# A change to a kernel

A Trainium2 kernel in raw Bass. Each change is traced through the code before it is run; then its result is given, and at the end why.

## The inputs

From the reference program:

~~~python
D_MODEL = 1024
BATCH = 1
SEQ = 1024
DEPTH = 1
CHUNK = 64
HEAD_DIM = 64
PLE_DIM = 256
EPS = 1e-6
A_HEADS = 8
A_KV_HEADS = 2
A_GROUP = A_HEADS // A_KV_HEADS
A_WINDOW = 128
A_BAND_CHUNKS = A_WINDOW // CHUNK
A_WIDTH = A_HEADS * HEAD_DIM
A_QKV = (A_HEADS + 2 * A_KV_HEADS) * HEAD_DIM
B_HEADS = 16
B_HEAD_DIM = 64
B_WIDTH = B_HEADS * B_HEAD_DIM
B_GROUPS = 2
B_STATE = 128
B_CONV = 4
B_XBC = B_WIDTH + 2 * B_GROUPS * B_STATE
B_IN = B_WIDTH + B_XBC + B_HEADS
C_HEADS = 8
C_WIDTH = C_HEADS * HEAD_DIM
C_LEFT_CHUNKS = 8
C_BAND_CHUNKS = C_LEFT_CHUNKS + 1
C_REL_FUTURE = CHUNK - 1
C_REL_PAST = 256
C_REL_SIZE = C_REL_FUTURE + C_REL_PAST + 1
C_QKV = 3 * C_WIDTH
MIX_WIDTH = A_WIDTH + B_WIDTH + C_WIDTH
IN_WIDTH = A_QKV + B_IN + C_QKV
PEER_HEADS = 8
PEER_KEYS = 128
PEER_EXPERTS = PEER_KEYS * PEER_KEYS
PEER_KEY_DIM = 256
PEER_TOPK = 16
PEER_TOKEN_BLOCK = 128
kernel_name = "hybrid_stream_swa_ssd_chunkrel_peer"
~~~

The reference program's inputs, by name, type and shape:

~~~text
x: float32 [1, 1024, 1024]
p: float32 [1, 1, 1024, 256]
mix_norm: float32 [1, 1024]
w_in: float32 [1, 1024, 4880]
a_q_norm: float32 [1, 64]
a_k_norm: float32 [1, 64]
a_sinks: float32 [1, 8]
a_out_norm: float32 [1, 512]
b_conv_w: float32 [1, 4, 1536]
b_conv_b: float32 [1, 1536]
b_dt_bias: float32 [1, 16]
b_a_log: float32 [1, 16]
b_d: float32 [1, 16]
b_out_norm: float32 [1, 1024]
c_q_norm: float32 [1, 64]
c_k_norm: float32 [1, 64]
c_rel_bias: float32 [1, 8, 320]
c_out_norm: float32 [1, 512]
w_out: float32 [1, 2048, 1024]
ffn_norm: float32 [1, 1024]
peer_w_query: float32 [1, 1024, 2048]
peer_sub_keys: float32 [1, 8, 2, 128, 128]
peer_u: float32 [1, 16384, 1024]
peer_v: float32 [1, 16384, 1024]
ple_norm: float32 [1, 1024]
ple_w_gate: float32 [1, 1024, 1024]
ple_w_proj: float32 [1, 256, 1024]
~~~

## The kernel

This version passes the check below. Parts that the changes do not touch are left out, as marked.

~~~python
from contextlib import ExitStack
import numpy as np
import concourse.bass as bass
from concourse import mybir
F32 = mybir.dt.float32
U32 = mybir.dt.uint32
ALU = mybir.AluOpType
ACT = mybir.ActivationFunctionType
AX = mybir.AxisListType
P = 128
SEQ, D = 1024, 1024
TILES = SEQ // P
DCH = D // P
CHUNK, HD = 64, 64
# ... lines 15 to 19 left out
B_WIDTH, B_HEADS, B_GROUPS, B_CONV = 1024, 16, 2, 4
B_HALF = B_WIDTH // B_GROUPS
# ... lines 22 to 30 left out
PH, PK, PKD, TOPK = 8, 128, 256, 16
KK = PH * TOPK
GT = 2
GROUPS = TILES // GT
NG = GT * P
RW, UNIT, WCH = 3, 512, 4
RU, RV, Q = 8, 8, 4
# ... lines 38 to 43 left out
PART = 2 * TOPK
SEG_PARTS = 4
# ... lines 46 to 63 left out
    at = [((i + 0.5) / len(steps), n, i) for n, steps in enumerate(lists) for i in range(len(steps))]
# ... lines 65 to 75 left out
    for n, (_, t) in enumerate(c_items(g, half)):
# ... lines 77 to 150 left out
    turned = [[("y_t", "b", t, half) for half in range(2)] for t in tiles_of(g)]
    mixed = [("y_t", which, t, 0) for which in "ac" for t in tiles_of(g)]
# ... lines 153 to 217 left out
    for g, (begin, end) in zip(range(1, GROUPS), FRONT_SPANS):
        steps = front_steps(g) + query_steps(g, range(QUERY_UNITS))
        cost = np.cumsum([PACE.get(st[0], 0.2) for st in steps])
        n, first, last = begin, slot_time(begin), slot_time(end)
# ... lines 222 to 247 left out
class Bank:
    def __init__(self, place, before, waits, begin, done):
        self.place, self.n, self.waits, self.begin, self.done = place, before, waits, begin, done
class BankPlan:
    def __init__(self):
        self.filled, self.copied, self.banks, self.used = {}, {}, {}, {}
        self.last, self.held, self.turn = {}, {}, 0
    def take(self, key, pool, width, copies, counted=True, hold=False):
# ... lines 256 to 260 left out
        begin = self.copied.get(name, 0)
        self.banks[key] = Bank(name, self.filled.get(name, 0), waits, begin, begin + copies)
        self.filled[name] = self.filled.get(name, 0) + counted
        self.copied[name] = begin + copies
# ... lines 265 to 274 left out
def plan_banks():
    plan = BankPlan()
    copies_of = dict(akv=3, aq=2, ck=2, cq=2, cv=1)
    singles = dict(n1_t=1, a_k=GT, a_turn=1, c_turn=1, a_t=1, c_u=1, x=3, z=1, dt=1, b_turn=2, b_cb=2, b_off=1, b_diag=1,
                   b_state=1, y_t=1, n2_t=1, q_t=1, q_s=1, rows=1, w_turn=1, g_p=1, g_t=1)
# ... lines 280 to 284 left out
    for n, step in order:
# ... lines 286 to 304 left out
        elif kind in ("a_s", "c_s"):
# ... lines 306 to 318 left out
        elif kind in ("g_mm", "g_ple") and at[1] == 0:
            plan.take((kind, at[0]), pool, 2, 1, hold=(kind == "g_ple" and at[0] == LAST))
        elif kind in singles:
            t = at[1] if kind == "y_t" else at[0]
            plan.take(step, pool, 1, 4 if kind in ("n1_t", "y_t", "g_t") and by_scalar(kind, t) else singles[kind])
# ... lines 324 to 330 left out
class Trunk:
    def __init__(self, nc, ctx, io):
# ... lines 333 to 336 left out
        self.bank = plan.banks
# ... lines 338 to 342 left out
        self.ps = ctx.enter_context(nc.psum_tensor("ps", [P, 8, 512], F32))
# ... lines 344 to 347 left out
        HB = GT * B_HEADS
# ... lines 349 to 353 left out
        self.mix_gain, self.out_gain, self.ple_gain, self.qk_gain, self.sink, rows, taps, self.conv_bias, wdt = self.const_parts()
        self.rows = rows.rearrange("p (j h) -> p j h", h=B_HEADS)
        self.taps = taps.rearrange("p (c j) -> p c j", j=B_CONV)
        self.wdt = wdt.rearrange("p (c n) -> p c n", n=B_HEADS)
# ... lines 358 to 372 left out
        self.from_start = sb("from_start", [P, HB])
# ... lines 374 to 402 left out
        self.xend = cut(7168, 1024)
# ... lines 404 to 415 left out
        self.y_b = arena(2048, 2048).rearrange("p (t n) -> p t n", n=B_WIDTH)
# ... lines 417 to 465 left out
        self.after = dram("after", (SEQ, D))
        self.cs_rows = dram("cs_rows", (GT * B_HEADS, P))
# ... lines 468 to 482 left out
        self.filled = {p: sem(f"filled_{p}") for p in used}
        self.copied = {p: sem(f"copied_{p}") for p in used}
# ... lines 485 to 514 left out
        at, parts = 0, []
# ... lines 516 to 550 left out
def sync_program(nc, sp, k, io):
    x = io["x"][0]
    rows = lambda ap, t: ap[t * P:(t + 1) * P, :]
    pitch = C_NEAR + P
    every = k.c_bias_all.rearrange("q (h m) -> q h m", h=C_HEADS)
    def filled(key):
        b = k.bank[key]
        sp.wait_ge(k.filled[b.place], b.n + 1)
    def copied(key):
        b = k.bank[key]
        sp.wait_ge(k.copied[b.place], b.done)
# ... lines 562 to 571 left out
    def load_x(t):
        sp.dma_start(k.x_in[:, t % 2, :], rows(x, t)).then_inc(k.x_here[t % 2], 16)
    def load_c_bias(g, i):
        sp.dma_start(k.c_bias[:, i % 2, C_FAR:], k.c_bias_all[:, i * C_NEAR:(i + 1) * C_NEAR]).then_inc(k.bias_in[i % 2], 16)
    def begin():
# ... lines 577 to 597 left out
    def before_out(g):
        copied(("y_t", "b", g * GT + GT - 1, 1))
        for lt in range(GT):
            sp.dma_start(k.h_of(g * GT + lt), rows(x, g * GT + lt)).then_inc(k.h_in[lt], 16)
# ... lines 602 to 604 left out
    def keep_tiles(g):
        for t in filter(through_hbm, tiles_of(g)):
            sp.wait_ge(k.un_full, t + 1)
            sp.dma_start(rows(k.stream, t), k.h_of(t)).then_inc(k.h_out, 16)
# ... lines 609 to 613 left out
    def seg_rows(t):
        sp.wait_ge(k.cs_out, 16)
        src = k.cs_rows[t * B_HEADS:(t + 1) * B_HEADS, :].rearrange("h l -> (h l)").partition_broadcast(P)
        sp.dma_start(k.seg_early[t].rearrange("p b n -> p (b n)"), src).then_inc(k.seg1_in if t else k.seg0_in, 16)
    def stream_in(t):
# ... lines 619 to 623 left out
        sp.dma_start(k.tile_io[:, t % 2, :], rows(k.stream, t)).then_inc(k.tile_here, 16)
# ... lines 625 to 629 left out
    def gate_tile(t):
        if t:
            filled(("g_p", t - 1))
        sp.dma_start(k.p_tok, rows(io["p"][0, 0], t)).then_inc(k.p_in, 16)
        if t < LAST - KEPT:
# ... lines 635 to 637 left out
            sp.dma_start(k.hg[:, t % 2, :], rows(k.after, t)).then_inc(k.hg_in[t % 2], 16)
    def store(t):
        if t < LAST:
            sp.wait_ge(k.g_done, t + 1)
            sp.dma_start(rows(k.out, t), k.sum_of(t)).then_inc(k.stored, 16)
            return
        for half in range(2):
            sp.wait_ge(k.g_done, t + 1 + half)
            sp.dma_start(rows(k.out, t)[:, half_of(half)], k.hg[:, t % 2, half_of(half)]).then_inc(k.stored, 16)
    begin()
    for step in whole_program(LATER["SP"]):
# ... lines 649 to 672 left out
        elif kind == "y_t" and at[0] == "b" and at[1] % GT == GT - 1 and at[2]:
# ... lines 674 to 678 left out
        elif kind == "add" and at[0] < LAST - KEPT:
            sp.wait_ge(k.sum_full, at[0] + 1)
            sp.dma_start(rows(k.after, at[0]), k.tile_io[:, at[0] % 2, :]).then_inc(k.after_out, 16)
# ... lines 682 to 691 left out
def gpsimd_program(nc, pool, k, io):
# ... lines 693 to 715 left out
    def gather_u(n):
# ... lines 717 to 725 left out
        row, here, _ = k.u_slot(n)
        nc.gpsimd.indirect_dma_start(row, None, io["peer_u"][0],
                                     bass.IndirectOffsetOnAxis(ap=k.idx_u[:, t % 2, j:j + 1], axis=0)).then_inc(here, 16)
    def gather_v(n):
        m, r = divmod(n, PART)
        column = r % Q * (PART // Q) + r // Q
        if r == 0:
            b = k.bank["rows", m]
# ... lines 734 to 738 left out
        row, here, _ = k.v_slot(n)
# ... lines 740 to 747 left out
def scalar_program(nc, act, k):
    chain = Chain(act, k.act_link)
    act_fn = nc.scalar.activation
    def filled(key):
        b = k.bank[key]
        act.wait_ge(k.filled[b.place], b.n + 1)
        return b, k.place[b.place], k.copied[b.place]
    def copied(key):
        b = k.bank[key]
        act.wait_ge(k.copied[b.place], b.done)
    def root(mean, width):
        return act_fn(mean, mean, ACT.Sqrt, bias=k.eps[:, 0:1], scale=1.0 / width)
    def n1(g):
# ... lines 761 to 763 left out
        if g == 0:
            chain.link(act_fn(k.ms[:, 0:1], k.eps[:], ACT.Sqrt, bias=k.eps[:, 0:1], scale=1.0))
# ... lines 766 to 770 left out
        for lt in range(GT):
            act.wait_ge(k.n1_rs, GT * g + lt + 1)
            act_fn(k.xn[:, lt, :], k.x_in[:, lt, :], ACT.Copy, scale=k.ms[:, lt:lt + 1]).then_inc(k.xn_full, 1)
    def a_bias(g):
# ... lines 775 to 780 left out
        for i in range(A_HEADS):
            slope = float(np.float32(2.0 ** (-8.0 * (i + 1) / A_HEADS)))
            act_fn(k.a_bias[:, i, :], k.dist[:], ACT.Copy, scale=slope).then_inc(k.a_bias_full, 1)
# ... lines 784 to 788 left out
    def project(g, unit, half):
        if half == 0:
            return
        for lt, t in enumerate(tiles_of(g)):
            _, ps, copied_ = filled(("p", g, unit, lt))
            if unit == "akv":
                squares(g, unit, lt, ps[:, 0:P], P, copied_)
                act_fn(k.kn_a[:, lt, :], ps[:, 0:P], ACT.Copy).then_inc(copied_, 1)
                act_fn(k.v_a[:, t % 3, :], ps[:, P:2 * P], ACT.Copy).then_inc(copied_, 1)
            elif unit == "aq":
                squares(g, unit, lt, ps, UNIT, copied_)
                act_fn(k.qn_a[:, lt].rearrange("p a s d -> p s a d"), ps.rearrange("p (s a d) -> p s a d", s=2, d=HD),
                       ACT.Copy).then_inc(copied_, 1)
            elif unit == "cv":
                act_fn(k.v_c[:, t % 6, :], ps, ACT.Copy).then_inc(copied_, 1)
            elif unit in ("ck", "cq"):
                squares(g, unit, lt, ps, UNIT, copied_)
                act_fn(k.cn[:, "kq".index(unit[1]), lt, :], ps, ACT.Copy).then_inc(copied_, 1)
            else:
                act_fn(k.q[:, lt, :], ps, ACT.Copy).then_inc(copied_, 1)
    def head_roots(g, kind):
        last = k.sq_no[g, "aq" if kind == "a" else kind, GT - 1]
        act.wait_ge(k.sq_sum, last + 1)
        at, n = dict(a=(0, 20), ck=(20, 16), cq=(36, 16))[kind]
        root(k.hm[:, at:at + n], HD).then_inc(k.rooted, 1)
    def gains():
        act.wait_ge(k.qk_ready, 2)
    def a_k(g):
        if g == 0:
            gains()
        _, ps, copied_ = filled(("a_k", g))
        for lt, t in enumerate(tiles_of(g)):
            act_fn(k.kT_a[:, t % 3, :], ps[:, lt * P:(lt + 1) * P], ACT.Copy, scale=k.qk_gain[:, 1:2]).then_inc(copied_, 1)
    def a_turn(t):
        _, ps, copied_ = filled(("a_turn", t))
        lt = t % GT
        act_fn(k.qT_a[:, :, lt * P:(lt + 1) * P], ps.rearrange("p (a n) -> p a n", n=P), ACT.Copy, scale=k.qk_gain[:, 0:1]).then_inc(copied_, 1)
    def c_turn(t, kind):
        _, ps, copied_ = filled(("c_turn", t, kind))
        lt = t % GT
        dst, gain = ((k.kT_c[:, :, t % 6, :], k.qk_gain[:, 3:4]) if kind == "ck" else
                     (k.qT_c[:, :, lt * P:(lt + 1) * P], k.qk_gain[:, 2:3]))
        act_fn(dst, ps.rearrange("p (a n) -> p a n", n=P), ACT.Copy, scale=gain).then_inc(copied_, 1)
    def a_s(t, p):
# ... lines 833 to 835 left out
        for side in range(2):
            i = p + 4 * side
            part = k.a_logits[:, o % 2, side, 0:n]
            act_fn(part, part, ACT.Exp, bias=k.a_neg[:, lt, i:i + 1], scale=-1.0, accum_out=k.a_sum[:, lt, i:i + 1]).then_inc(k.a_p_full, 1)
    def copy_turned(key, no, n):
        _, ps, copied_ = filled(key)
        act_fn((k.pT_a if key[0] == "a_t" else k.pT_c)[:, no % 2, 0:n, :], ps[:, 0:n * P].rearrange("p (k n) -> p k n", n=P), ACT.Copy).then_inc(copied_, 1)
    def a_o(t):
        act.wait_ge(k.se_full, t + 1)
        part = k.a_sink[:, t % GT, :]
        act_fn(part, part, ACT.Exp, scale=-1.0).then_inc(k.se_exp, 1)
    def c_s(g, half, n):
# ... lines 848 to 851 left out
        act_fn(part, part, ACT.Exp, bias=k.c_neg[:, lt, i:i + 1], scale=-1.0, accum_out=k.c_sum[:, lt, i:i + 1]).then_inc(k.c_p_full, 1)
    def x_copy(g, c):
        _, ps, copied_ = filled(("x", g, c))
# ... lines 855 to 861 left out
        act_fn(raw[:, 0:B_CONV - 1], k.hist[:, c, :], ACT.Copy).then_inc(k.raw_full, 1)
        act_fn(raw[:, B_CONV - 1:], ps[:, 0:NG], ACT.Copy).then_inc(copied_, 1)
        act_fn(k.xbc[:, c, :], ps[:, 0:NG], ACT.Identity, scale=k.taps[:, c, B_CONV - 1:B_CONV],
               bias=k.conv_bias[:, c:c + 1]).then_inc(copied_, 1)
        act.wait_ge(k.raw_full, o + 1)
        act_fn(k.hist[:, c, :], ps[:, NG - B_CONV + 1:NG], ACT.Copy).then_inc(copied_, 1)
# ... lines 868 to 870 left out
    def dt_soft(g):
        if g == 0:
            act.wait_ge(k.consts_in, 16)
            act_fn(k.rows[:, 1, :], k.rows[:, 1, :], ACT.Exp).then_inc(k.rows_ready, 1)
        act.wait_ge(k.dt_soft, g + 1)
        chain.link(act_fn(k.soft[:, 1, :], k.soft[:, 1, :], ACT.Exp, scale=-1.0))
        act_fn(k.soft[:, 1, :], k.soft[:, 1, :], ACT.Ln, bias=1.0).then_inc(k.dt_exp, 1)
    def cs(g):
        b, ps, copied_ = filled(("cs", g))
        n = GT * B_HEADS
        act_fn(k.cs[:], ps[:, 0:n], ACT.Copy).then_inc(copied_, 1)
        if g == 0:
            act_fn(k.csT[:], ps[0:n, P:2 * P], ACT.Copy).then_inc(copied_, 1)
        act_fn(k.from_start[:], ps[:, 0:n], ACT.Exp).then_inc(copied_, 1)
# ... lines 885 to 887 left out
    def z(t, u):
        _, ps, copied_ = filled(("z", t, u))
        act_fn(k.z_of(t // GT)[:, t % GT, u * UNIT:(u + 1) * UNIT], ps, ACT.Copy).then_inc(copied_, 1)
    def y_n(g):
# ... lines 892 to 899 left out
        act.wait_ge(k.yn_rs, g + 1)
        for i, part in enumerate(parts):
            act_fn(part, part, ACT.Copy, scale=k.ms[:, 2 + i:3 + i]).then_inc(k.yn_full, 1)
    def b_seg_part(t, i):
        g, lt = divmod(t, GT)
        b, ps, copied_ = filled(("b_seg", t, i))
        if i == 0 and lt == 0:
            act.wait_ge(k.pv_done, k.pv_no["c_v", g, 1, len(c_units(g, 1)) - 1] + 1)
        elif i == 0:
            filled(("b_diag", t - 1, 1))
        heads = B_HEADS // SEG_PARTS
        for j in range(heads):
            hd = i * heads + j
            at = lt * B_HEADS + hd
            last = act_fn(k.seg[:, hd, :], ps[:, j * P:(j + 1) * P], ACT.Relu, bias=k.cs[:, at:at + 1], scale=-1.0)
        last.then_inc(copied_, 1)
        if i == SEG_PARTS - 1:
            act.wait_ge(copied_, b.done)
            act_fn(k.seg, k.seg, ACT.Exp, scale=-1.0).then_inc(k.seg_exp, 1)
    def b_seg(t):
        act.wait_ge(k.seg1_in if t else k.seg0_in, 16)
        lt, seg = t % GT, k.seg_of(t)
        for hd in range(B_HEADS):
            at = lt * B_HEADS + hd
            last = act_fn(seg[:, hd, :], seg[:, hd, :], ACT.Relu, bias=k.cs[:, at:at + 1], scale=-1.0)
# ... lines 925 to 930 stand in the diff
    def z_silu(g):
        for t in tiles_of(g):
            for u in range(2):
                copied(("z", t, u))
        act_fn(k.z_of(g), k.z_of(g), ACT.Silu).then_inc(k.z_full, 1)
    def b_n(t, n):
        act.wait_ge(k.gated, t + n)
        if t >= GT:
            act.wait_ge(k.bn_full, t)
        at = 6 + t % GT
        for i in range(n):
            lt = t % GT + i
            chain.link(act_fn(k.z_of(t // GT)[:, lt, :], k.y_b[:, lt, :], ACT.Square, accum_out=k.ms[:, at + i:at + i + 1]))
        root(k.ms[:, at:at + n], B_WIDTH).then_inc(k.bn_root, 1)
        act.wait_ge(k.bn_rs, norm_no(t) + 1)
        for i in range(n):
            y = k.y_b[:, t % GT + i, :]
            act_fn(y, y, ACT.Copy, scale=k.ms[:, at + i:at + i + 1]).then_inc(k.bn_full, 1)
    def n2(t, n):
        g = t // GT
        for lt in range(t % GT, t % GT + n):
            copied(("o", g, 1, lt))
        for i in range(t, t + n):
            chain.link(act_fn(k.un[:, i % GT, :], k.h_of(i), ACT.Square, accum_out=k.rs[:, i:i + 1]))
        root(k.rs[:, t:t + n], D).then_inc(k.n2_root, 1)
    def hold(t):
        copied(("o", t // GT, 1, 0))
        act.wait_ge(k.after_out, 16 * (t - 1))
        act_fn(k.tile_io[:, t % 2, :], k.h_of(t), ACT.Copy).then_inc(k.tile_held, 1)
    def n2_t(t, half):
        _, ps, copied_ = filled(("n2_t", t, half))
        lt = t % GT
        act_fn(k.uT[:, 4 * half:4 * half + 4, lt * P:(lt + 1) * P], ps.rearrange("p (c n) -> p c n", n=P), ACT.Copy).then_inc(copied_, 1)
    def q_t(t, u):
        _, ps, copied_ = filled(("q_t", t, u))
        act_fn(k.qT[:, t % GT, :], ps, ACT.Copy).then_inc(copied_, 1)
    def q_s(t, u):
        _, ps, copied_ = filled(("q_s", t, u))
        if t >= 2:
            act.wait_ge(k.scores_taken, (t - 2) * PH + 2 * u + 2)
        act_fn(k.scores[:, t % 2, 2 * u:2 * u + 2, :], ps.rearrange("p (h n) -> p h n", h=2), ACT.Copy).then_inc(copied_, 1)
# ... lines 972 to 980 left out
    def w_turn(m):
        _, ps, copied_ = filled(("w_turn", m))
        act_fn(k.wT[:], ps[:, 0:PART], ACT.Copy).then_inc(copied_, 1)
    def rows_of_values(m):
        _, ps, copied_ = filled(("rows", m))
        if m >= 2:
            _, here, count = k.v_slot((m - 1) * PART - 1)
            act.wait_ge(here, count)
        act_fn(k.idx_v[:, m % 2, :], ps[:, 0:PART], ACT.Copy).then_inc(copied_, 1)
    def copy_scaled(key, dst, gains):
        _, ps, copied_ = filled(key)
        for c in range(4):
            act_fn(dst[:, c, :], ps[:, c * P:(c + 1) * P], ACT.Copy, scale=gains[:, c:c + 1]).then_inc(copied_, 1)
    def n1_t(t, half):
        four = slice(4 * half, 4 * half + 4)
        copy_scaled(("n1_t", t, half), k.uT[:, four, t % GT * P:(t % GT + 1) * P], k.mix_gain[:, four])
    def y_t(which, t, half):
        at = dict(a=0, b=4 + 4 * half, c=12)[which]
        copy_scaled(("y_t", which, t, half), k.yT[:, at:at + 4, t % GT * P:(t % GT + 1) * P], k.out_gain[:, at:at + 4])
    def g_t(t, half):
        four = slice(4 * half, 4 * half + 4)
        copy_scaled(("g_t", t, half), k.fT[:, four, :], k.ple_gain[:, four])
    spread = k.spread[:, 32:].rearrange("k (b c q m) -> k b c q m", b=2, c=EDGE, q=Q)
    def spread_weights(b):
# ... lines 1005 to 1009 left out
        for s in range(Q):
            own = slice(s * PART, (s + 1) * PART)
            src = k.wT[own, :].rearrange("k (q c) -> k c q", q=Q)[:, b % 2 * EDGE:(b % 2 + 1) * EDGE, :]
            act_fn(spread[own, b % 2, :, :, s], src, ACT.Copy).then_inc(k.spread_full, 1)
# ... lines 1014 to 1022 left out
        chain.link(act_fn(k.g_square, k.sum_of(t), ACT.Square, accum_out=k.g_ms[:, 0:1]))
        root(k.g_ms[:, 0:1], D).then_inc(k.g_root, 1)
    def g_p(t):
        _, ps, copied_ = filled(("g_p", t))
        act_fn(k.p_T, ps[:, 0:PLE].rearrange("p (c n) -> p c n", n=P), ACT.Copy).then_inc(copied_, 1)
    def g_sig(t):
        b, ps, copied_ = filled(("g_mm", t))
# ... lines 1030 to 1032 left out
        if t < LAST:
            act_fn(k.gate, ps, ACT.Sigmoid, scale=k.g_ms[:, 0:1]).then_inc(copied_, 1)
            return
        for half in range(2):
            act.wait_ge(k.filled[b.place], b.n + 1 + half)
            act_fn(k.gate[:, half_of(half)], ps[:, half_of(half)], ACT.Sigmoid, scale=k.g_ms[:, 0:1]).then_inc(copied_, 1)
    act.wait_ge(k.consts_made, 6)
    for step in whole_program(LATER["ACT"]):
# ... lines 1041 to 1051 left out
            a_turn(*at)
        elif kind == "c_turn":
            c_turn(*at)
        elif kind == "a_s":
            a_s(*at)
        elif kind == "a_t":
            copy_turned(step, k.pv_no["a_v", at[0], at[1]], 2 * min(at[0] + 1, 2))
        elif kind == "a_o":
            a_o(*at)
        elif kind == "c_s":
            c_s(*at)
        elif kind == "c_u":
            copy_turned(step, k.pv_no["c_v", at[0], at[1], at[2]], len(c_units(at[0], at[1])[at[2]]))
        elif kind == "x":
            x_copy(*at)
        elif kind == "x_silu":
            x_silu(*at)
        elif kind == "dt_soft":
            dt_soft(*at)
        elif kind == "cs":
            cs(*at)
        elif kind == "z":
            z(*at)
        elif kind == "y_n":
# ... lines 1076 to 1081 stand in the diff
            z_silu(*at)
        elif kind == "b_n":
            b_n(*at)
        elif kind == "n2":
            n2(*at)
        elif kind == "n2_t":
            n2_t(*at)
        elif kind == "hold":
            hold(*at)
        elif kind == "q_t":
            q_t(*at)
        elif kind == "q_s":
            q_s(*at)
        elif kind == "g_exp":
            g_exp(*at)
        elif kind == "gelu":
            gelu(*at)
        elif kind == "n1_t" and by_scalar("n1_t", at[0]):
            n1_t(*at)
        elif kind == "y_t" and by_scalar("y_t", at[1]):
            y_t(*at)
        elif kind == "g_t" and by_scalar("g_t", at[0]):
            g_t(*at)
        elif kind == "rows":
# ... lines 1106 to 1116 left out
def vector_program(nc, dve, k):
    chain = Chain(dve, k.dve_link)
    tt, ts, stt = nc.vector.tensor_tensor, nc.vector.tensor_scalar, nc.vector.scalar_tensor_tensor
    heads = lambda ap, d=HD: ap.rearrange("p (h d) -> p h d", d=d)
    spread_heads = lambda ap, n: ap.unsqueeze(2).broadcast_to([P, n, HD])
    by_tile = lambda ap: ap.rearrange("p (t h) -> p t h", h=B_HEADS)
    row_of = lambda j: k.rows[:, j:j + 1, :].broadcast_to([P, GT, B_HEADS])
    def filled(key):
        b = k.bank[key]
        dve.wait_ge(k.filled[b.place], b.n + 1)
        return b, k.place[b.place], k.copied[b.place]
    def copied(key):
        b = k.bank[key]
        dve.wait_ge(k.copied[b.place], b.done)
    def make_c_bias():
# ... lines 1132 to 1134 left out
        chain.link(ts(k.ext[:, 0:far], k.head_row[:, REL_SIZE - 1:REL_SIZE].broadcast_to([C_HEADS, far]), 1.0, None, ALU.mult))
        rest = C_NEAR + P - far - REL_SIZE
        chain.link(ts(k.ext[:, far + REL_SIZE:], k.head_row[:, 0:1].broadcast_to([C_HEADS, rest]), 1.0, None, ALU.mult))
        ts(k.ext, k.ext, k.head_row[:, REL_SIZE - 1:REL_SIZE], -1.0, ALU.subtract, ALU.mult).then_inc(k.ext_made, 1)
    def make_a_bias():
        dve.wait_ge(k.a_dist, 1)
        other = k.cand.rearrange("p a b -> p (a b)")
        chain.link(ts(other, k.dist[:], -1.0, None, ALU.mult))
        chain.link(tt(k.dist[:], k.dist[:], other, ALU.max))
# ... lines 1144 to 1147 left out
    def scale_gains():
        dve.wait_ge(k.consts_in, 16)
        for j in (0, 2):
            ts(k.qk_gain[:, j:j + 1], k.qk_gain[:, j:j + 1], -HD ** -0.5, None, ALU.mult).then_inc(k.qk_ready, 1)
        ts(k.sink, k.sink, -1.0, None, ALU.mult).then_inc(k.sink_turned, 1)
# ... lines 1153 to 1155 left out
    def n1_t(t, half):
        if t == 0 and half == 0:
            dve.wait_ge(k.consts_in, 16)
        _, ps, copied_ = filled(("n1_t", t, half))
        lt = t % GT
        tt(k.uT[:, 4 * half:4 * half + 4, lt * P:(lt + 1) * P], ps.rearrange("p (c n) -> p c n", n=P),
           k.mix_gain[:, 4 * half:4 * half + 4].unsqueeze(2).broadcast_to([P, 4, P]), ALU.mult).then_inc(copied_, 1)
    def square_sums(g, unit):
        for lt in range(GT):
            b = k.bank["p", g, unit, lt]
            at, n = dict(akv=(lt * 10 + 8, 2), aq=(lt * 10, 8), ck=(20 + lt * 8, 8), cq=(36 + lt * 8, 8))[unit]
            dve.wait_ge(k.copied[b.place], b.begin + 1)
            o = k.sq_no[g, unit, lt]
            nc.vector.tensor_reduce(k.hm[:, at:at + n], heads(k.sq[:, o % 2, 0:n * HD]), axis=AX.X, op=ALU.add).then_inc(k.sq_sum, 1)
    def head_roots(g, kind):
        dve.wait_ge(k.rooted, k.root_no["root", g, kind] + 1)
        at, n = dict(a=(0, 20), ck=(20, 16), cq=(36, 16))[kind]
        chain.link(nc.vector.reciprocal(k.hm[:, at:at + n], k.hm[:, at:at + n]))
        for lt in range(GT):
            if kind == "a":
                for unit in ("akv", "aq"):
                    copied(("p", g, unit, lt))
                part = k.kn_a[:, lt, :].rearrange("p (h d) -> p h d", d=HD)
                tt(part, part, spread_heads(k.hm[:, lt * 10 + 8:lt * 10 + 10], 2), ALU.mult).then_inc(k.hn_full, 1)
                part = k.qn_a[:, lt].rearrange("p a s d -> p s a d")
                scale = k.hm[:, lt * 10:lt * 10 + 8].rearrange("p (s a) -> p s a", s=2).unsqueeze(3).broadcast_to([P, 2, 4, HD])
                tt(part, part, scale, ALU.mult).then_inc(k.hn_full, 1)
            else:
                copied(("p", g, kind, lt))
                part = heads(k.cn[:, "kq".index(kind[1]), lt, :])
                tt(part, part, spread_heads(k.hm[:, at + lt * 8:at + lt * 8 + 8], 8), ALU.mult).then_inc(k.hn_full, 1)
    def a_s(t, p):
        _, ps, copied_ = filled(("a_s", t, p))
# ... lines 1189 to 1195 left out
        for side in range(2):
            i = p + 4 * side
            nc.vector.tensor_tensor_reduce(
                out=k.a_logits[:, o % 2, side, 0:n], in0=ps[:, side * 512:side * 512 + n], in1=k.a_bias[:, i, 2 * P - n:],
                scale=1.0, scalar=k.sink[:, i:i + 1], op0=ALU.add, op1=ALU.min, accum_out=k.a_neg[:, lt, i:i + 1]).then_inc(copied_, 1)
    def a_o(t):
# ... lines 1202 to 1204 left out
        tt(k.a_sink[:, lt, :], k.sink[:], k.a_neg[:, lt, :], ALU.subtract).then_inc(k.se_full, 1)
# ... lines 1206 to 1208 left out
        chain.link(tt(total, total, k.a_sink[:, lt, :], ALU.add))
# ... lines 1210 to 1212 left out
        tt(heads(k.y_a[:, lt, :]), heads(k.place[b.place]), spread_heads(total, A_HEADS), ALU.mult).then_inc(k.copied[b.place], 1)
# ... lines 1214 to 1218 left out
    def c_s(g, half, no):
        _, ps, copied_ = filled(("c_s", g, half, no))
# ... lines 1221 to 1225 left out
        nc.vector.tensor_tensor_reduce(
            out=k.c_logits[:, o % 2, 0:n], in0=ps[:, 0:n], in1=k.c_bias[:, i % 2, C_KEYS - n:], scale=1.0, scalar=-NEG,
            op0=ALU.add, op1=ALU.min, accum_out=k.c_neg[:, lt, i:i + 1]).then_inc(copied_, 1)
    def c_o(g, half):
# ... lines 1230 to 1234 left out
        for lt in range(GT):
            ins = tt(heads(k.y_c[:, lt, half * 256:(half + 1) * 256]), heads(k.place[b.place][:, lt * 256:(lt + 1) * 256]),
                     spread_heads(k.c_sum[:, lt, half * 4:half * 4 + 4], 4), ALU.mult)
            ins.then_inc(k.copied[b.place], 1)
    def x_conv(g, c):
# ... lines 1240 to 1242 left out
        for j in range(B_CONV - 1):
            ins = stt(a, k.raw[:, c % 2, j:j + NG], k.taps[:, c, j:j + 1], a, ALU.mult, ALU.add)
# ... lines 1245 to 1247 left out
    def dt(g):
        _, ps, copied_ = filled(("dt", g))
        if g == 0:
            dve.wait_ge(k.consts_in, 16)
        tt(by_tile(k.soft[:, 0, :]), by_tile(ps[:, 0:GT * B_HEADS]), row_of(0), ALU.add).then_inc(copied_, 1)
    def dt_soft(g):
        copied(("dt", g))
        chain.link(ts(k.soft[:, 2, :], k.soft[:, 0, :], 0.0, None, ALU.max))
        stt(k.soft[:, 1, :], k.soft[:, 2, :], 2.0, k.soft[:, 0, :], ALU.mult, ALU.subtract).then_inc(k.dt_soft, 1)
        dve.wait_ge(k.dt_exp, g + 1)
        tt(k.dt[:], k.soft[:, 1, :], k.soft[:, 2, :], ALU.add).then_inc(k.dt_done, 1)
        dve.wait_ge(k.dt_done, g + 1)
        if g == 0:
            dve.wait_ge(k.rows_ready, 1)
        if g >= 2:
            filled(("b_seg", g * GT - 1, SEG_PARTS - 1))
        stt(by_tile(k.dtA[:]), by_tile(k.dt[:]), -1.0, row_of(1), ALU.mult, ALU.mult).then_inc(k.dtA_full, 1)
    def cs(g):
        b, ps, copied_ = filled(("cs", g))
        n = GT * B_HEADS
        dve.wait_ge(copied_, b.begin + (3 if g else 4))
        tt(k.to_end[:], ps[:, 2 * P:2 * P + n], k.cs[:], ALU.subtract).then_inc(copied_, 1)
    def of_heads(table, t, c):
        at = t % GT * B_HEADS + c * 8
        return spread_heads(table[:, at:at + 8], 8)
    def b_turn(t, c):
# ... lines 1274 to 1280 stand in the diff
        tt(heads(k.cbm, P), heads(ps[:, 2 * P:4 * P], P), k.tri[:].unsqueeze(1).broadcast_to([P, B_GROUPS, P]), ALU.mult).then_inc(copied_, 1)
    def b_off(t, c):
        g, o = t // GT, t * B_GROUPS + c
        b, ps, copied_ = filled(("b_off", t, c))
# ... lines 1285 to 1291 stand in the diff
            copied(("b_cb", t))
        part = k.seg_of(t)[:, c * 8:c * 8 + 8, :]
        tt(part, part, k.cbm[:, c * P:(c + 1) * P].unsqueeze(1).broadcast_to([P, 8, P]), ALU.mult).then_inc(k.m_full, 1)
        dve.wait_ge(copied_, b.done)
        copied(("b_turn", t, c))
        y = k.y_b[:, t % GT, cols]
        tt(y, y, k.xend[:, cols], ALU.add).then_inc(k.off_added, 1)
        dve.wait_ge(k.off_added, o + 1)
        tt(heads(k.xend[:, cols]), heads(k.xdt[:, cols]), of_heads(k.to_end, t, c), ALU.mult).then_inc(k.xend_full, 1)
    def b_diag(t, c):
        _, ps, copied_ = filled(("b_diag", t, c))
        y = k.y_b[:, t % GT, c * B_HALF:(c + 1) * B_HALF]
        tt(y, ps, y, ALU.add).then_inc(copied_, 1)
    def b_state(t, c):
        _, ps, copied_ = filled(("b_state", t, c))
        dve.wait_ge(k.state_full, t * B_GROUPS + c + 1)
        part = k.state[:, c * B_HALF:(c + 1) * B_HALF]
        tt(part, ps, part, ALU.add).then_inc(copied_, 1)
    def z_gate(t):
        dve.wait_ge(k.z_full, t // GT + 1)
        for c in range(B_GROUPS):
            copied(("b_diag", t, c))
        y = k.y_b[:, t % GT, :]
        tt(y, y, k.z_of(t // GT)[:, t % GT, :], ALU.mult).then_inc(k.gated, 1)
    def y_t(which, t, half):
        _, ps, copied_ = filled(("y_t", which, t, half))
        lt = t % GT
        at = dict(a=0, b=4 + 4 * half, c=12)[which]
        tt(k.yT[:, at:at + 4, lt * P:(lt + 1) * P], ps.rearrange("p (c n) -> p c n", n=P),
           k.out_gain[:, at:at + 4].unsqueeze(2).broadcast_to([P, 4, P]), ALU.mult).then_inc(copied_, 1)
    def o_half(g, c, lt):
        _, ps, copied_ = filled(("o", g, c, lt))
        dve.wait_ge(k.h_in[lt], 16 * (g + 1))
        h = k.h_of(g * GT + lt)[:, c * UNIT:(c + 1) * UNIT]
        tt(h, ps, h, ALU.add).then_inc(copied_, 1)
# ... lines 1327 to 1330 left out
    def n2(t, n):
# ... lines 1332 to 1338 left out
        for lt in range(t % GT, t % GT + n):
            stt(k.un[:, lt, :], k.h_of(g * GT + lt), k.rs[:, g * GT + lt:g * GT + lt + 1], k.gain_row[:], ALU.mult, ALU.mult).then_inc(k.un_full, 1)
# ... lines 1341 to 1346 left out
    def top(kk, step):
# ... lines 1348 to 1357 left out
        elif step == 2:
            dve.wait_ge(k.scores_taken, kk + 1)
            chain.link(nc.vector.tensor_copy(k.top_f[:], k.top_i[:]))
            chain.link(tt(k.cand, k.top[:, 0, :].unsqueeze(2).broadcast_to([P, TOPK, TOPK]),
# ... lines 1362 to 1367 left out
        elif step == 4:
# ... lines 1369 to 1373 left out
            chain.link(tt(k.hot[:], k.pair_f[:].unsqueeze(2).broadcast_to([P, 2 * TOPK, TOPK]),
                          k.steps16[:].unsqueeze(1).broadcast_to([P, 2 * TOPK, TOPK]), ALU.is_equal))
            by_side = k.hot[:].rearrange("p (a s) b -> p a s b", a=2)
            chain.link(tt(by_side, by_side, k.top_f[:].unsqueeze(2).broadcast_to([P, 2, TOPK, TOPK]), ALU.mult))
            chain.link(nc.vector.tensor_reduce(k.halves[:], by_side, axis=AX.X, op=ALU.add))
        else:
            par, at = kk // PH % 2, kk % PH * TOPK
            if kk >= 2 * PH:
                b = k.bank["rows", (kk - 2 * PH) // 2]
                dve.wait_ge(k.filled[b.place], b.n + 1)
                _, here, count = k.u_slot((kk - 2 * PH + 1) * TOPK - 1)
                dve.wait_ge(here, count)
            chain.link(stt(k.row_f[:, par, at:at + TOPK], k.halves[:, 0, :], float(PK), k.halves[:, 1, :], ALU.mult, ALU.add))
            nc.vector.tensor_copy(k.idx_u[:, par, at:at + TOPK], k.row_f[:, par, at:at + TOPK]).then_inc(k.idx_full, 1)
            ts(k.negbest[:], k.best[:, 0:1], -1.0, None, ALU.mult).then_inc(k.best_full, 1)
    def g_norm(kk):
        dve.wait_ge(k.gexp_full, kk + 1)
        chain.link(nc.vector.reciprocal(k.gsum[:], k.gsum[:]))
        at = kk % PH * TOPK
        ts(k.gates[:, kk // PH % 2, at:at + TOPK], k.gexp[:], k.gsum[:, 0:1], None, ALU.mult).then_inc(k.gates_full, 1)
    def keep_un(t):
# ... lines 1395 to 1403 left out
        stt(k.un_ps, k.tile_io[:, t % 2, :], k.rs[:, t:t + 1], k.gain_row[:], ALU.mult, ALU.mult).then_inc(k.un_kept, 1)
    def dot(n):
# ... lines 1406 to 1410 left out
        nc.vector.tensor_tensor_reduce(out=row, in0=row, in1=k.un_ps, scale=1.0, scalar=0.0, op0=ALU.mult, op1=ALU.add,
                                       accum_out=k.dots[:, t % 2, j:j + 1]).then_inc(k.u_free, 1)
    def weigh(m):
# ... lines 1414 to 1418 left out
        t, part = m // PARTS, slice(m % PARTS * PART, (m % PARTS + 1) * PART)
        tt(k.weights[:, part], k.dots[:, t % 2, part], k.gates[:, t % 2, part], ALU.mult).then_inc(k.weights_full, 1)
    def add_values(t):
# ... lines 1422 to 1428 left out
        if t < LAST:
            place = k.sum_of(t) if t >= LAST - KEPT else k.tile_io[:, t % 2, :]
            tt(place, k.acc_ps, k.tile_io[:, t % 2, :], ALU.add).then_inc(k.sum_full, 1)
            return
        dve.wait_ge(k.stored, 16 * LAST)
        for half in range(2):
            cols = half_of(half)
            tt(k.hg[:, LAST % 2, cols], k.acc_ps[:, cols], k.tile_io[:, LAST % 2, cols], ALU.add).then_inc(k.sum_full, 1)
    def g_t(t, half):
        _, ps, copied_ = filled(("g_t", t, half))
        tt(k.fT[:, half * 4:half * 4 + 4, :], ps.rearrange("p (c n) -> p c n", n=P),
           k.ple_gain[:, half * 4:half * 4 + 4].unsqueeze(2).broadcast_to([P, 4, P]), ALU.mult).then_inc(copied_, 1)
    def g_out(t):
        b, ps, copied_ = filled(("g_ple", t))
        if t == LAST:
            mixed = k.bank["g_mm", t]
            for half in range(2):
                cols = half_of(half)
                dve.wait_ge(k.copied[mixed.place], mixed.begin + 1 + half)
                tt(k.gate[:, cols], ps[:, cols], k.gate[:, cols], ALU.mult).then_inc(copied_, 1)
                dve.wait_ge(copied_, b.begin + 1 + half)
                tt(k.hg[:, t % 2, cols], k.hg[:, t % 2, cols], k.gate[:, cols], ALU.add).then_inc(k.g_done, 1)
            return
        copied(("g_mm", t))
        tt(k.gate, ps, k.gate, ALU.mult).then_inc(copied_, 1)
        dve.wait_ge(copied_, b.done)
        tt(k.sum_of(t), k.sum_of(t), k.gate, ALU.add).then_inc(k.g_done, 1)
    for step in whole_program(LATER["DVE"]):
# ... lines 1457 to 1492 left out
        elif kind == "b_turn":
            b_turn(*at)
        elif kind == "b_cb":
            b_cb(*at)
        elif kind == "b_off":
            b_off(*at)
# ... lines 1499 to 1507 left out
        elif kind == "y_t" and not by_scalar("y_t", at[1]):
            y_t(*at)
# ... lines 1510 to 1531 left out
def tensor_program(nc, pe, k):
# ... lines 1533 to 1543 left out
    def copied(key):
        b = k.bank[key]
        pe.wait_ge(k.copied[b.place], b.done)
# ... lines 1547 to 1550 left out
    def cols(t):
        return slice(t % GT * P, (t % GT + 1) * P)
    def n1_t(t, half):
        pe.wait_ge(k.xn_full, t + 1)
        ps, filled = open_(("n1_t", t, half))
# ... lines 1556 to 1559 left out
    def project(g, unit, half):
        if unit == "akv":
# ... lines 1562 to 1565 left out
            for lt, t in enumerate(tiles_of(g)):
                ps, filled = open_(("p", g, unit, lt))
                for c in range(DCH):
                    last = mm(ps[:, 0:2 * P], k.uT[:, c, cols(t)], w[:, c, :], start=(c == 0), stop=(c == DCH - 1))
# ... lines 1570 to 1579 left out
        for lt, t in enumerate(tiles_of(g)):
            ps, filled = again(("p", g, unit, lt)) if half else open_(("p", g, unit, lt))
            for c in range(WCH):
                last = mm(ps, k.uT[:, half * WCH + c, cols(t)], w[:, c, :], start=(half == 0 and c == 0), stop=(half == 1 and c == WCH - 1))
# ... lines 1584 to 1589 left out
        ps, filled = open_(("a_k", g))
# ... lines 1591 to 1596 left out
        ps, filled = open_(("a_turn", t))
# ... lines 1598 to 1602 left out
        ps, filled = open_(("c_turn", t, kind))
# ... lines 1604 to 1609 left out
    def a_s(t, p):
        copied(("a_turn", t))
        copied(("a_k", t // GT))
        ps, filled = open_(("a_s", t, p))
        for n, kt in enumerate(a_keys(t)):
            for side in range(2):
                half = slice(side * HD, (side + 1) * HD)
                at = side * 512 + n * P
                last = mm(ps[:, at:at + P], k.qT_a[half, p, cols(t)], k.kT_a[half, kt % 3, :], start=True, stop=True)
# ... lines 1619 to 1622 left out
        ps, filled = open_(("a_t", t, p))
# ... lines 1624 to 1629 left out
    def a_v(t, p):
        copied(("a_t", t, p))
        ps, _ = open_(("a_out", t)) if p == 0 else again(("a_out", t))
        no, n = k.pv_no["a_v", t, p], len(a_keys(t))
        for side in range(2):
            i = p + 4 * side
            for j, kt in enumerate(a_keys(t)):
                last = mm(ps[:, i * HD:(i + 1) * HD], k.pT_a[:, no % 2, side * n + j, :], k.v_a[:, kt % 3, side * HD:(side + 1) * HD],
                          start=(j == 0), stop=(j == n - 1))
        last.then_inc(k.pv_done, 1)
    def y_t(which, t, half):
        g = t // GT
        if which == "b":
            pe.wait_ge(k.bn_full, t + 1)
            src = k.y_b[:, t % GT, half * 512:(half + 1) * 512]
# ... lines 1645 to 1647 left out
        ps, filled = open_(("y_t", which, t, half))
# ... lines 1649 to 1651 left out
    def c_s(g, half, no):
# ... lines 1653 to 1655 left out
        ps, filled = open_(("c_s", g, half, no))
        side = slice(i % 2 * HD, (i % 2 + 1) * HD)
        for n, kt in enumerate(c_keys(t)):
            last = mm(ps[:, n * P:(n + 1) * P], k.qT_c[side, i // 2, cols(t)], k.kT_c[side, i // 2, kt % 6, :], start=True, stop=True)
# ... lines 1660 to 1664 left out
        ps, filled = open_(("c_u", g, half, u))
# ... lines 1666 to 1669 left out
    def c_v(g, half, u):
# ... lines 1671 to 1675 left out
        ps, _ = again(("c_out", g, half)) if u else open_(("c_out", g, half))
        no = k.pv_no["c_v", g, half, u]
        for j, (n, kt) in enumerate(parts):
            i, t = items[n]
            at = t % GT * 256 + i % 4 * HD
            last = mm(ps[:, at:at + HD], k.pT_c[:, no % 2, j, :], k.v_c[:, kt % 6, i * HD:(i + 1) * HD],
# ... lines 1682 to 1685 left out
        ps, filled = open_(("x", g, c))
# ... lines 1687 to 1689 left out
    def dt(g):
        if g == 0:
            pe.wait_ge(k.consts_in, 16)
        ps, filled = open_(("dt", g))
        for lt in range(GT):
            for c in range(DCH):
                last = mm(ps[:, lt * B_HEADS:(lt + 1) * B_HEADS], k.uT[:, c, lt * P:(lt + 1) * P], k.wdt[:, c, :],
                          start=(c == 0), stop=(c == DCH - 1))
        last.then_inc(filled, 1)
    def cs(g):
        pe.wait_ge(k.dtA_full, g + 1)
        ps, filled = open_(("cs", g))
        n = GT * B_HEADS
# ... lines 1703 to 1706 left out
    def b_seg(t, i):
        ps, filled = open_(("b_seg", t, i))
        heads = B_HEADS // SEG_PARTS
        for j in range(heads):
            at = t % GT * B_HEADS + i * heads + j
            last = mm(ps[:, j * P:(j + 1) * P], k.dtA[:, at:at + 1].broadcast_to([P, P]), k.tri[:], start=True, stop=True)
        last.then_inc(filled, 1)
    def b_turn(t, c):
        pe.wait_ge(k.silu_full, t // GT + 1)
        ps, filled = open_(("b_turn", t, c))
        for j in range(4):
            last = turn(ps[:, j * P:(j + 1) * P], k.xbc[:, 4 * c + j, cols(t)], ident)
        last.then_inc(filled, 1)
    def b_cb(t):
        ps, filled = open_(("b_cb", t))
        for c in range(B_GROUPS):
            turn(ps[:, c * P:(c + 1) * P], k.xbc[:, 8 + c, cols(t)], ident)
        for c in range(B_GROUPS):
            last = mm(ps[:, (2 + c) * P:(3 + c) * P], k.xbc[:, 8 + c, cols(t)], k.xbc[:, 8 + B_GROUPS + c, cols(t)], start=True, stop=True)
        last.then_inc(filled, 1)
    def half_of_b(c):
        return slice(c * B_HALF, (c + 1) * B_HALF)
    def b_off(t, c):
        if t:
            copied(("b_state", t - 1, c))
        else:
            pe.wait_ge(k.zeroed, 3)
        ps, filled = open_(("b_off", t, c))
        mm(ps, k.xbc[:, 8 + B_GROUPS + c, cols(t)], k.state[:, half_of_b(c)], start=True, stop=True).then_inc(filled, 1)
    def b_diag(t, c):
        pe.wait_ge(k.m_full, t * B_GROUPS + c + 1)
        ps, filled = open_(("b_diag", t, c))
        for j in range(8):
            hd = c * 8 + j
            last = mm(ps[:, j * HD:(j + 1) * HD], k.seg_of(t)[:, hd, :], k.xdt[:, hd * HD:(hd + 1) * HD], start=True, stop=True)
        last.then_inc(filled, 1)
    def b_state(t, c):
        pe.wait_ge(k.xend_full, t * B_GROUPS + c + 1)
        copied(("b_cb", t))
        ps, filled = open_(("b_state", t, c))
        mm(ps, k.bnat[:, c * P:(c + 1) * P], k.xend[:, half_of_b(c)], start=True, stop=True).then_inc(filled, 1)
    def z(t, u):
        w = [block(t // GT, U_Z + 2 * u + half) for half in range(2)]
        ps, filled = open_(("z", t, u))
        for c in range(DCH):
            last = mm(ps, k.uT[:, c, cols(t)], w[c // WCH][:, c % WCH, :], start=(c == 0), stop=(c == DCH - 1))
        last.then_inc(filled, 1)
    def o(g, c, part):
        w = block(g, U_O + o_order(g).index((c, part)))
        if c == 0:
            for t in tiles_of(g):
                copied(("y_t", *(("a", t, 0), ("c", t, 0), ("b", t, 0), ("b", t, 1))[part]))
        for lt, t in enumerate(tiles_of(g)):
            ps, filled = again(("o", g, c, lt)) if part else open_(("o", g, c, lt))
            for j in range(WCH):
                last = mm(ps, k.yT[:, k.o_chunks[part] + j, cols(t)], w[:, j, :], start=(part == 0 and j == 0), stop=(part == 3 and j == WCH - 1))
# ... lines 1763 to 1768 left out
        ps, filled = open_(("n2_t", t, half))
# ... lines 1770 to 1775 left out
        ps, filled = open_(("q_t", t, u))
# ... lines 1777 to 1782 left out
        ps, filled = open_(("q_s", t, u))
# ... lines 1784 to 1791 left out
    def rows_of_values(m):
        pe.wait_ge(k.idx_full, 2 * (m + 1))
        ps, filled = open_(("rows", m))
# ... lines 1795 to 1797 left out
        ps, filled = open_(("w_turn", m))
        turn_part(ps, k.weights[:, m % PARTS * PART:(m % PARTS + 1) * PART]).then_inc(filled, 1)
    def values(t, c):
# ... lines 1801 to 1808 left out
        for j in range(Q):
            _, here, count = k.v_slot(t * P + c * Q + j)
            pe.wait_ge(here, count)
        for half in range(2):
            for j in range(Q):
                row, _, _ = k.v_slot(t * P + c * Q + j)
# ... lines 1815 to 1820 left out
        ps, filled = open_(("g_p", t))
# ... lines 1822 to 1831 left out
        ps, filled = open_(("g_t", t, half))
# ... lines 1833 to 1841 left out
        ps, filled = again(("g_mm", t))
# ... lines 1843 to 1853 left out
        ps, filled = again(("g_ple", t))
# ... lines 1855 to 1860 left out
    for step in whole_program(LATER["PE"]):
# ... lines 1862 to 1878 left out
        elif kind == "y_t":
            y_t(*at)
# ... lines 1881 to 1894 left out
        elif kind == "b_turn":
            b_turn(*at)
        elif kind == "b_cb":
            b_cb(*at)
        elif kind == "b_off":
            b_off(*at)
# ... lines 1901 to 1914 left out
        elif kind == "rows":
# ... lines 1916 to 1930 left out
def build(nc, io, out):
    with ExitStack() as ctx:
# ... lines 1933 to 1936 left out
        def _(sp):
            sync_program(nc, sp, k, io)
        @block.gpsimd
        def _(pool):
            gpsimd_program(nc, pool, k, io)
        @block.scalar
        def _(act):
            scalar_program(nc, act, k)
        @block.vector
        def _(dve):
            vector_program(nc, dve, k)
        @block.tensor
        def _(pe):
            tensor_program(nc, pe, k)
_INS = ["x", "p", "c_rel_bias", "ffn_norm", "peer_u", "peer_v", "ple_w_gate", "ple_w_proj"]
def weight_blocks(w_in, w_out, w_query):
    rows = WCH * P
# ... lines 1954 to 1957 left out
    for at in [0, c0 + C_WIDTH, c0, c0 + 2 * C_WIDTH]:
# ... lines 1959 to 1990 left out
~~~

## The check

Each version is built for the chip and then run in the instruction-level simulator with its race detector on. The run must end, and the outputs must be finite and agree with the reference within bounds. A version can fail by a data race, a semaphore race, a deadlock, NaN or inf, wrong values, a read of memory that it has not written, or a refusal by the build. The simulator fills memory that was never written with NaN and refuses most reads of bytes that still belong to an earlier tile. The race detector takes semaphore waits and drains, with what follows from them, as order. Queue order serves between TensorE's matmuls and transposes, except in the row-tile case below; on another engine it does not order a compute instruction's write after an earlier compute instruction's read, whatever the distance. It also counts as data races, when nothing orders them, two engines on one PSUM bank and 32-partition quadrant, reads included; two matmuls from different row tiles of one tiling mode into one bank and quadrant; and two Pool instructions in which different Q7 cores both read or both write the same 16 partitions, the cores being counted from each operand's start partition. A wait on an engine's compute instruction covers its earlier compute instructions. Most reads of SBUF or PSUM bytes last written under another tensor's name are refused, padding included.

## Change 1, to the kernel above

~~~diff
--- before.py
+++ after.py
@@ -925,6 +925,19 @@
         last.then_inc(k.seg_rel, 1)
         act.wait_ge(k.seg_rel, t + 1)
         act_fn(seg, seg, ACT.Exp, scale=-1.0).then_inc(k.seg_exp, 1)
+    def scale_heads(dst, ps, table, at):
+        for j in range(8):
+            cols = slice(j * HD, (j + 1) * HD)
+            last = act_fn(dst[:, cols], ps[:, cols], ACT.Copy, scale=table[:, at + j:at + j + 1])
+        return last
+    def b_turn(t, c):
+        b, ps, copied_ = filled(("b_turn", t, c))
+        copied(("y_t", "b", t - GT, 1))
+        act.wait_ge(copied_, b.begin + 1)
+        scale_heads(k.y_b[:, t % GT, c * B_HALF:(c + 1) * B_HALF], ps, k.rows[:, 2, :], c * 8).then_inc(copied_, 1)
+    def b_off(t, c):
+        _, ps, copied_ = filled(("b_off", t, c))
+        scale_heads(k.xend[:, c * B_HALF:(c + 1) * B_HALF], ps, k.from_start, t % GT * B_HEADS + c * 8).then_inc(copied_, 1)
     def b_cb(t):
         _, ps, copied_ = filled(("b_cb", t))
         act_fn(k.bnat, ps[:, 0:2 * P], ACT.Copy).then_inc(copied_, 1)
@@ -1076,6 +1089,10 @@
             y_n(*at)
         elif kind == "b_seg":
             (b_seg if at[0] < GT else b_seg_part)(*at)
+        elif kind == "b_turn" and at[0] >= GT:
+            b_turn(*at)
+        elif kind == "b_off" and at[0] >= GT:
+            b_off(*at)
         elif kind == "b_cb":
             b_cb(*at)
         elif kind == "z_silu":
@@ -1274,7 +1291,8 @@
         _, ps, copied_ = filled(("b_turn", t, c))
         cols = slice(c * B_HALF, (c + 1) * B_HALF)
         tt(heads(k.xdt[:, cols]), heads(ps), of_heads(k.dt, t, c), ALU.mult).then_inc(copied_, 1)
-        tt(heads(k.y_b[:, t % GT, cols]), heads(ps), spread_heads(k.rows[:, 2, c * 8:c * 8 + 8], 8), ALU.mult).then_inc(copied_, 1)
+        if t < GT:
+            tt(heads(k.y_b[:, t % GT, cols]), heads(ps), spread_heads(k.rows[:, 2, c * 8:c * 8 + 8], 8), ALU.mult).then_inc(copied_, 1)
     def b_cb(t):
         b, ps, copied_ = filled(("b_cb", t))
         dve.wait_ge(copied_, b.begin + 1)
@@ -1285,7 +1303,8 @@
         if c == 0:
             dve.wait_ge(k.tables_full, g + 1)
         cols = slice(c * B_HALF, (c + 1) * B_HALF)
-        tt(heads(k.xend[:, cols]), heads(ps), of_heads(k.from_start, t, c), ALU.mult).then_inc(copied_, 1)
+        if t < GT:
+            tt(heads(k.xend[:, cols]), heads(ps), of_heads(k.from_start, t, c), ALU.mult).then_inc(copied_, 1)
         tt(heads(k.state[:, cols]), heads(k.state[:, cols]), of_heads(k.whole, t, c), ALU.mult).then_inc(k.state_full, 1)
         if c == 0:
             dve.wait_ge(k.seg_exp, t + 1)
~~~

### Trace

1. The hunks, in order.
 - ACT gains `scale_heads` (eight `ACT.Copy` instructions of 64 columns with a per-partition scale). It also gains `b_turn`, which reads the b_turn bank and `k.rows[:, 2, :]`, writes `k.y_b`, and increments that bank's `copied`. Its `b_off` reads the b_off bank and `k.from_start`, writes `k.xend`, and increments `copied`.
 - ACT dispatch: both run for `at[0] >= GT`, that is t = 2..7, as GT = 2 and TILES = 8.
 - DVE `b_turn`: the `y_b` product is kept only for t < 2.
 - DVE `b_off`: the `xend` product is kept only for t < 2. The state scaling, mask, add and second `xend` write stay.

2. Counts. `singles` has `b_turn=2` and `b_off=1`, and the plan is unchanged. For t = 2, c = 0, DVE increments b_turn's `copied` once with `k.xdt`, making begin+1. ACT's `act.wait_ge(copied_, b.begin + 1)` then passes, and the last of its eight copies makes begin+2 = `b.done`. For b_off, ACT's eighth copy is the only increment. For t = 1, DVE makes both increments as before. For t = 7 the counts are those of t = 2. Only `last` carries the increment, but the check says that a wait on an engine's compute instruction covers its earlier compute instructions, so all eight copies are covered.

3. Can different increments satisfy the wait on begin+1? `copied` is per place, and the bank is refilled only after its earlier copies are complete (`open_` is left out, but it serves this for every bank). Within one fill DVE is first and ACT second, chained by the wait. No alternative increment reaches the value.

4. PSUM bank conflict. In `b_turn` both DVE and ACT read the same bank, and the Trainium skill's PSUM page counts read against read as a collision. DVE's only remaining read for t >= 2 is the `xdt` product, which carries the increment that ACT awaits. In `b_off`, DVE's only read of `ps` was the removed product; what remains touches SBUF only. The banks are therefore read by one engine at a time.

5. Operands. `k.rows[:, 2, :]` is [P, 16]; index `c * 8 + j` runs 0..15. `k.from_start` is [P, 32]; `t % GT * 16 + c * 8 + j` reaches 31 at t = 7, c = 1, j = 7. This matches `of_heads`. `dst` and `ps` are [P, 512], sliced 64 at a time. ACT may read PSUM and take a [P, 1] scale, as `copy_scaled` already does. `Copy` multiplies by the scale with no bias, so the values equal the old products.

6. Is `k.rows[:, 2, :]` present for ACT? It comes from the constants; `act.wait_ge(k.consts_in, 16)` stands in `dt_soft(0)`, before any tile of group 1. ACT's own write touches row 1 only.

7. `k.from_start`, read after write on ACT. `cs(g)` writes it on ACT, and a later ACT instruction uses it as its scale; queue order alone does not make that safe. DVE `cs(g)` waits `copied_` at `b.begin + 3` for g >= 1. The printed ACT increments are `k.cs` and `from_start`, and the third must come from lines 885 to 887, left out. So that wait covers `from_start`. DVE then runs `b_turn(t, c)`, whose increment ACT awaits before its `b_off(t, c)`. In addition ACT's last `b_seg_part` waits on its own `copied_` at `b.done`, which covers earlier ACT work. Either path orders the read, given that cs(g) comes before the tile's steps.

8. `k.from_start`, write after read. ACT's eight reads for t = 3 come before the `cs(2)` write, and ACT queue order is not enough. DVE `b_off(3, c)` has `dve.wait_ge(copied_, b.done)`. The later DVE `dtA` for g = 2 increments `dtA_full`, PE `cs(2)` waits for it, and ACT `cs(2)` waits for `filled`. That is a full chain from the reads to the write, on the same DVE order that the old DVE read relied on. It needs DVE's `dt_soft(2)` after `b_off(3, 1)`; the step list is left out.

9. `k.xend`, written by ACT. The last earlier accesses at t = 1, c = 0 are DVE's add from `xend`, DVE's write with `to_end`, and PE's `b_state(1, 0)` read. PE `b_off(2, 0)` begins with `copied(("b_state", t - 1, c))`; DVE increments that after `b_state` was filled. ACT's `filled(("b_off", 2, 0))` therefore stands behind all three. Afterwards, DVE's `dve.wait_ge(copied_, b.done)` precedes `tt(y, y, k.xend...)`, and `off_added` orders the rewrite. At t = 7 the same lines apply.
 `xend` is a cut of a larger area. ACT `b_turn(t, c)` has already joined DVE's history up to its `b_turn`, and `filled` joins PE's. What else overlays the cut is left out.

10. `k.y_b`, written by ACT. The earlier contents are tile t - 2. `copied(("y_t", "b", t - GT, 1))` follows PE's half-1 transposition, and PE's half 0 precedes it. PE waited on `bn_full`, so ACT's in-place scaling in `b_n` is complete as well. Other users of those arena bytes, possibly `h_of`, were ordered before the old DVE write. ACT now waits on the DVE `xdt` instruction directly before that old place, so it inherits every wait and every earlier DVE access. Afterwards, `copied(("b_turn", t, c))` in DVE `b_off` stands before `y` is read, and `b_diag` and `z_gate` follow it.

11. Removed lines on DVE. The `xdt` product's neighbour was the `y_b` product, and no wait went with it. `xdt` is read by DVE after `copied(("b_turn", t, c))`, which covers it, and PE's `b_diag` follows `m_full`, issued after `xdt`. `tables_full`, `state_full` and the `seg_exp` wait remain in DVE `b_off`.

12. Can the engines wait in a ring? DVE `b_off(2, 1)` needs ACT `b_off(2, 1)`, and that needs only PE's fill and ACT's earlier steps. One ACT step is sensitive: `b_seg_part(3, 0)` waits `filled(("b_diag", 2, 1))`, which needs `m_full` from DVE `b_off(2, 1)`. If ACT's list put `b_seg(3, 0)` before `b_off(2, 1)`, that would be a cycle. The order and `LATER["ACT"]` are left out. In a tile-by-tile order `b_off(2, 1)` precedes the next tile's segment, as `k.seg` is one reused buffer. DVE's `seg_exp` wait at t + 1 comes after its `b_turn`, so ACT's `b_turn` wait does not depend on it. The y_t wait concerns the previous group, which is earlier in the list. No cycle follows from the printed lines.

13. Weighing. Counts, banks, operands and both transferred buffers close. The riskiest new access is ACT's write of `k.xend`; PE's `copied(("b_state", t - 1, c))` ahead of the b_off fill closes it. The remaining risk is a deadlock through the unseen ACT order, then an unseen overlay of `xend`. The forecast is that the version will pass.

Verdict before the run: it passes the check (chance of passing: 77 in 100).

### Result

The version passed the check. It also gave the right result on a Trainium2 chip.

## Why change 1 passed

A near version failed with a data race:

~~~text
PsumBankConflict: PSUM bank conflict (core 0): Activation READ(ps) and the earlier DVE READ(ps) both use PSUM bank 1, partitions 0-31, and nothing orders them: the earlier instruction is DVE instruction #954 and engine Activation is only synchronized with DVE instructions through #910.
Prior Instruction I-13566 : DVE TensorTensor wait:S[filled_b1]>=35 out=[dt.float32@front_set+6144:[[26118, 128], [1, 512]]] in=[dt.float32@ps_set+512:[[4096, 128], [1, 512]], dt.float32@dt_set:[[32, 128], [1, 8], [0, 64]]] op=AluOpType.mult  update:S[copied_b1]++1
[cut]
~~~

From that version to this one:

~~~diff
--- before.py
+++ after.py
@@ -932,5 +932,7 @@
         return last
     def b_turn(t, c):
-        _, ps, copied_ = filled(("b_turn", t, c))
+        b, ps, copied_ = filled(("b_turn", t, c))
+        copied(("y_t", "b", t - GT, 1))
+        act.wait_ge(copied_, b.begin + 1)
         scale_heads(k.y_b[:, t % GT, c * B_HALF:(c + 1) * B_HALF], ps, k.rows[:, 2, :], c * 8).then_inc(copied_, 1)
     def b_off(t, c):
~~~

The change splits one PSUM bank between two readers. For t >= 2, DVE still reads the b_turn bank for `k.xdt`, and ACT now reads the same bank for `k.y_b`. Both become ready on the same `filled` count, which orders each reader after TensorE but not against the other. The rule is stated by the check and by the Trainium skill's PSUM page: two engines on one bank and quadrant collide, reads included.

The line that keeps them apart is `act.wait_ge(copied_, b.begin + 1)`. The `xdt` product makes begin+1, and ACT's last copy makes begin+2, which is `b.done`.

The near version lacked that wait. Its message names an Activation READ(ps) and DVE instruction #954, a multiply of `ps_set+512` by `dt_set`, in bank 1, partitions 0-31. That is the `xdt` product: it has `update:S[copied_b1]++1`, the very increment now awaited. ACT was synchronized only through #910. In the kernel before the change both products ran on DVE, so no second engine read the bank.

The b_off bank needs no such wait, because for t >= 2 DVE no longer reads it. The added `copied(("y_t", "b", t - GT, 1))` concerns the old `y_b` contents, not this bank; a version without it alone was not run.

The trace in hindsight. The forecast was right. Step 4 decided it, with the counts of step 2: `xdt` is DVE's remaining read of the bank and carries the increment that ACT awaits.

One number is false. Step 8 says "ACT's eight reads for t = 3"; there are eight per c, so sixteen, and its chain, given the step order that it names, covers both halves.

The cycle in step 12 is false as stated. In DVE `b_off` the mask product increments `m_full` before `dve.wait_ge(copied_, b.done)`, so `m_full` from DVE `b_off(2, 1)` does not need ACT's `b_off(2, 1)`. By the printed lines the ring would close if ACT's list put `b_seg(3, 0)` before `b_off(2, 0)`, whose copies DVE awaits before it reaches `b_off(2, 1)`.

Step 13 names the `k.xend` write as the riskiest access, whereas the near version broke at the bank of step 4.

Steps 7 (the third increment), 8, 9 (overlays of `xend`), 10 ("possibly `h_of`") and 12 (ACT's order) rest partly on left-out lines. The pass settles the doubts over step order and overlays for the checker; the chip gave the right result.

To carry over. When one of two reads of a PSUM bank and 32-partition quadrant moves to another engine, check that the second reader is ordered after the first, as here by a wait on the first reader's completion count, since a shared wait on the fill does not order two reads.
